# A change to a kernel

A Trainium2 kernel in raw Bass for eight cores. Each change is traced through the code before it is run; then its result is given, and at the end why.

## The inputs

From the reference program:

~~~python
D_MODEL = 1024
BATCH = 16
SEQ = 4096
DEPTH = 1
GRID_W = 64
CTX_LEN = 256
POOL_WIDTH = 512
POOL_WINDOWS = (2, 4, 8, 16)
POOL_GROUPS = len(POOL_WINDOWS)
POOL_GC = POOL_WIDTH // POOL_GROUPS
N_HEADS = 16
N_KV_HEADS = 4
GROUP = N_HEADS // N_KV_HEADS
HEAD_DIM = 64
ATTN_WIDTH = N_HEADS * HEAD_DIM
KV_WIDTH = N_KV_HEADS * HEAD_DIM
WINDOW = 128
Q_BLOCK = 128
ROPE_BASE = 10000.0
ROPE_AXIS_DIM = HEAD_DIM // 2
EPS = 1e-6
NEG_INF = -1e30
SPLITS = (POOL_WIDTH, POOL_WIDTH, ATTN_WIDTH, KV_WIDTH, KV_WIDTH, ATTN_WIDTH, 2 * D_MODEL)
IN_WIDTH = POOL_WIDTH * 2 + ATTN_WIDTH * 2 + KV_WIDTH * 2 + 2 * D_MODEL
K_OFF = 2 * POOL_WIDTH + ATTN_WIDTH
V_OFF = K_OFF + KV_WIDTH
kernel_name = "hybrid_pool_window_gqa_dit_block"
def setup_inputs(seed: int = 0) -> dict:
    key = jax.random.key(seed)
    ks = jax.random.split(key, 16)
    f32 = jnp.float32
    nrm = lambda k, shp, s: jax.random.normal(k, shp, f32) * s
    return {
        "x": nrm(ks[0], (BATCH, SEQ, D_MODEL), 1.0),
        "c": nrm(ks[1], (BATCH, D_MODEL), 1.0),
        "ctx": nrm(ks[2], (BATCH, CTX_LEN, D_MODEL), 1.0),
        "c_ctx": nrm(ks[3], (D_MODEL,), 1.0),
        "w_mod": nrm(ks[4], (DEPTH, D_MODEL, 3 * D_MODEL), 0.5 * D_MODEL ** -0.5),
        "b_mod": nrm(ks[5], (DEPTH, 3 * D_MODEL), 0.02),
        "norm_pre_g": 1.0 + nrm(ks[6], (DEPTH, D_MODEL), 0.05),
        "norm_post_g": 1.0 + nrm(ks[7], (DEPTH, D_MODEL), 0.05),
        "w_in": nrm(ks[8], (DEPTH, D_MODEL, IN_WIDTH), D_MODEL ** -0.5),
        "pool_w": nrm(ks[9], (DEPTH, POOL_GROUPS, POOL_GC, POOL_GC), POOL_GC ** -0.5),
        "pool_scale": 0.5 + nrm(ks[10], (DEPTH, POOL_WIDTH), 0.1),
        "sink": nrm(ks[11], (DEPTH, N_HEADS), 0.5),
        "w_branch_a": nrm(ks[12], (DEPTH, POOL_WIDTH, D_MODEL), POOL_WIDTH ** -0.5),
        "w_branch_b": nrm(ks[13], (DEPTH, ATTN_WIDTH, D_MODEL), ATTN_WIDTH ** -0.5),
        "w_out": nrm(ks[14], (DEPTH, D_MODEL, D_MODEL), D_MODEL ** -0.5),
    }
~~~

## The kernel

This version passes the check below. Parts that the changes do not touch are left out, as marked.

~~~python
import numpy as np
from contextlib import ExitStack
import concourse.bass as bass
import concourse.mybir as mybir
from concourse.ap import AP
from concourse.bass_utils import run_bass_kernel_spmd
F32 = mybir.dt.float32
BF16 = mybir.dt.bfloat16
AF = mybir.ActivationFunctionType
ALU = mybir.AluOpType
D = 1024
NCORES = 8
BPC = 2
CTX = 256
EPS = 1e-6
BIG = 3.0e38
NWB = 11
POOL_WINDOWS = (2, 4, 8, 16)
def rope_tables(L):
    nt = L // 128
    t = np.arange(L)
    freqs = (10000.0 ** (-np.arange(16, dtype=np.float64) / 16.0)).astype(np.float32)
    out = np.zeros((128, 2, L), np.float64)
    for a, pos in enumerate((t // 64, t % 64)):
        ang = (freqs[:, None] * pos.astype(np.float32)[None, :]).astype(np.float32).astype(np.float64)
        for g in range(4):
            out[32 * g + 16 * a:32 * g + 16 * a + 16, 0] = np.cos(ang)
            out[32 * g + 16 * a:32 * g + 16 * a + 16, 1] = np.sin(ang)
    return np.ascontiguousarray(out.reshape(128, 2, nt, 128).transpose(2, 0, 1, 3).reshape(nt, 128, 256).astype(np.float32))
def edge_tables():
    out = np.ones((2, 4, 8), np.float64)
    for g, w in enumerate(POOL_WINDOWS):
        h = w // 2
        for c in range(8):
            if c < h:
                out[0, g, c] = w / (c + h)
            back = 8 - c
            if back < h:
                out[1, g, c] = w / (back + h)
    return np.ascontiguousarray(np.broadcast_to(out.reshape(1, 64), (128, 64)).astype(np.float32))
def mask_tables():
    p = np.arange(128)[:, None]
    q = np.arange(128)[None, :]
    lo = p < 64
    m = np.zeros((128, 256), np.float32)
    m[:, 0:128] = np.where(np.where(lo, p <= q, q <= p), BIG, 0.0)
    m[:, 128:192] = np.where(lo & (q[:, 0:64] <= p), BIG, 0.0)
    m[:, 192:256] = np.where(~lo & (p <= q[:, 64:128]), BIG, 0.0)
    return m
SEMS = """
# ... lines 51 to 53 left out
sc_th trf_cp es_dn ctx_cp foldA_cp mgT_cp
k_mul q_mul msk_dn va_dn gb_dn ga_dn den_dn rec_dn yb_dn gA_dn gB_dn o_gn o_ev o_st n_ss md_dn ya_p ya_dn
sc_dn row_dn fin_dn end_dn wp_dn mdc_dn foldV_cp gt_dn ybT_cp
mh_dn sc0_dn sel_dn id_dn one_dn k_cmb q_cmb pl_op mg_dn n_rs o_rs xe_dn
c_ld bm_ld gp_ld sk_ld ed_ld gr_ld ps_ld pw_ld mk_ld xw_ld
wm0_ld wm1_ld wm2_ld wm3_ld wm4_ld wm5_ld
# ... lines 60 to 63 left out
def build_program(L):
    NT = L // 128
    TT = BPC * NT
    NR, NV, NH, NS = 4, 3, 4, 4
    FRONT = 3
    nc = bass.Bass("TRN2", target_bir_lowering=False, dynamic_dma_scratch_size=2048)
    def din(name, shape):
        return nc.dram_tensor(name, list(shape), F32, kind="ExternalInput").ap()
# ... lines 72 to 89 left out
    y_d = nc.dram_tensor("y", [BPC, L, D], F32, kind="ExternalOutput").ap()
    ggs_d = nc.dram_tensor("gg_scr", [BPC, D], F32, kind="ExternalOutput").ap()
    es = ExitStack()
    def view(t, off, dims):
        a = t[:]
        return AP(a.tensor, a.offset + off, [[a.ap[0][0], 128]] + [list(d) for d in dims])
    def pview(t, p0, pn, off, dims):
        a = t[p0:p0 + pn]
        return AP(a.tensor, a.offset + off, [[a.ap[0][0], pn]] + [list(d) for d in dims])
    def f32_at(t, off, dims):
        a = t[:].bitcast(F32)
        return AP(a.tensor, a.offset + off, [list(a.ap[0])] + [list(d) for d in dims])
    def bf_at(t, off, dims):
        a = t[:].bitcast(BF16)
        return AP(a.tensor, a.offset + off, [list(a.ap[0])] + [list(d) for d in dims])
    with es:
        S = {n: es.enter_context(nc.semaphore(n)) for n in SEMS}
        def sb(name, shape, dt):
            return es.enter_context(nc.sbuf_tensor("s_" + name, list(shape), dt))
        W = sb("W", [128, NWB, 8, 512], BF16)
# ... lines 110 to 122 left out
        vc = [sb(f"vc{i}", [128, 2, 4, 66], BF16) for i in range(2)]
        xs_ = [sb(f"xt{i}", [128, D], F32) for i in range(2)]
        xr = sb("xr", [128, D], F32)
        ropet = sb("ropet", [128, 2, 128], F32)
        xsb = sb("xsb", [128, D], BF16)
        hT = [sb(f"hT{i}", [128, 8, 128], BF16) for i in range(NH)]
        qT = [sb(f"qT{i}", [128, 2, 4, 128], BF16) for i in range(2)]
        scr = [sb(f"scr{i}", [128, 512], F32) for i in range(NS)]
        ub = sb("ub", [128, 512], F32)
        kTo = sb("kTo", [128, 2, 128], BF16)
        kTp = sb("kTp", [128, NV, 2, 128], BF16)
        Vr = [sb(f"Vr{i}", [128, 4, 66], BF16) for i in range(NV)]
        VA = sb("VA", [128, 4, 66], BF16)
        XW = NR * 128 + 16
# ... lines 137 to 143 left out
        PT = sb("PT", [128, 5, 4, 512], BF16)
# ... lines 145 to 147 left out
        ybT = sb("ybT", [128, 8, 128], BF16)
        mg = sb("mg", [128, D], BF16)
        mgT = sb("mgT", [128, 8, 128], BF16)
        small = sb("small", [128, 48], F32)
        pb = [es.enter_context(nc.psum_tensor(f"pb{i}", [128, 512], F32)) for i in range(8)]
        pbT = [t[:].bitcast(BF16) for t in pb]
        sinkb, cT, sc, mT, bmodT, gpreT = [xr[:, a:b] for a, b in ((0, 16), (16, 48), (48, 304), (304, 368), (368, 392), (392, 400))]
        scv = view(xr, 48, [[32, 8], [1, 4]])
        cTv = view(xr, 16, [[4, 8], [1, 4]])
        CT = [hTc, ybT[:]]
        STAGE = [f32_at(PT, 2048, [[1, D]]), f32_at(PT, 3072, [[1, D]]), f32_at(Wa, 0, [[1, D]]), f32_at(Wa, 1024, [[1, D]])]
        WM = [f32_at(wmf[0], 0, [[512, 8], [1, 512]]), f32_at(wmf[1], 0, [[512, 8], [1, 512]]),
              f32_at(W, 7 * 2048, [[512, 8], [1, 512]]), f32_at(W, 9 * 2048, [[512, 8], [1, 512]])]
        WM += WM[:2]
        def rope_at(t, x, n):
            if t in (1, 2):
                return f32_at(mgT, (t - 1) * 256 + x * 128, [[0, n], [1, 128]])
            return f32_at(ropet, x * 128, [[0, n], [1, 128]])
        def xpv(off, g0, ng, n):
            return view(xp, g0 * XW + off, [[XW, ng], [1, n]])
        def khalf(t, h):
            return ((t + 1 - h) % NV) * 256 + 64 * h
        SCB = [[0, 1, 2, 3], [6, 7, 0, 1], [5, 6, 7, 0], [3, 4, 5, 6], [1, 2, 3, 4]]
        BKV, BGM, BA, BO, BXA, BQ, BB, BPV, BGA, BGB = 4, [5, 2, 6, 2], [2, 7], [3, 4], 1, [7, 0], [5, 4], [0, 1, 3, 0], 5, [6, 7]
        BTX, BTY, BTM = 1, 3, 1
        BMOD, BFIN, BTRF, BCTX, BFOLD, BGATE = [0, 1, 4, 7], [2, 5, 0, 2], [3, 6, 1, 5, 0, 3], [3, 4, 2, 5], [6, 7, 0, 1, 2, 3, 4, 5], [0, 1]
        def bxa(t):
            return 2 if t == 1 else 7 if t == 0 else BXA
        def bkv(t):
            return 6 if t == 0 else BKV
        def ba(t, rd):
            return 3 if t == TT - 1 and rd == 0 else BA[rd]
        def bq(t, i):
            return [1, 4][i] if t == 0 else BQ[i]
        OWN, CTX0, NEAR, FAR, CTX1 = range(5)
        def ends(t):
            return t % NT == 0, t % NT == NT - 1
        def pl_cnt(t):
            return 4 * (t + 1) + sum(4 for u in range(t + 1) if u % NT in (0, NT - 1))
        ONES = [t for t in range(1, TT) if any(u >= 0 and u % NT in (0, NT - 1) and (u - 1) % NV == t % NV and u < t <= u + 2 for u in (t - 1, t - 2))]
        ONES = [t for t in ONES if (t - 2) % NT in (0, NT - 1)]
        def one_cnt(t):
            return 5 + sum(1 for u in ONES if u <= t)
        def xe_cnt(t):
            return sum((1 if u % NR == NR - 1 and (u + 1) % NT else 0) + (1 if u % NR == 0 else 0) for u in range(t + 1))
        def pe_program(pe):
            def tok(out, h, blk, c0, n):
                for k in range(8):
                    ins = pe.matmul(out=out, lhsT=h[:, k, :], rhs=W[:, blk, k, c0:c0 + n], start=(k == 0), stop=(k == 7))
                return ins
            def feat(bank, h, blk, nch, first=None):
                for c in range(nch):
                    for k in range(8):
                        if first is not None and c == 0:
                            pe.wait_ge(S["md_dn"], first + k + 1)
                        ins = pe.matmul(out=bank[:, c * 128:(c + 1) * 128], lhsT=W[:, blk, k, c * 128:(c + 1) * 128], rhs=h[:, k, :], start=(k == 0), stop=(k == 7))
                return ins
            def turn(out, src, ks=range(8)):
                for k in ks:
                    ins = pe.transpose(out=out[:, k * 128:(k + 1) * 128], in_=src[:, k * 128:(k + 1) * 128], identity=ident[:])
                return ins
            def mod_mm(blk):
                bank = pb[BMOD[blk] if blk < 4 else BGATE[blk - 4]]
                for k in range(8):
                    for j in range(4):
                        ins = pe.matmul(out=bank[32 * j:32 * j + 32, 0:128], lhsT=sc[:, k * 32:(k + 1) * 32], rhs=WM[blk][:, k, j * 128:(j + 1) * 128],
                                        start=(k == 0), stop=(k == 7))
                return ins
            def fin(blk):
                pe.wait_ge(S["row_dn"], blk + 1)
                pe.matmul(out=pb[BFIN[blk]][:, blk * 16:(blk + 1) * 16], lhsT=scr[blk % 2][:, 0:128], rhs=view(sel, 0, [[1, 16]]),
                          start=True, stop=True).then_inc(S["fin_mm"], 1)
            def turn_front(i, n):
                pe.wait_ge(S["n_sc"], n + 1)
                turn(pbT[BTRF[i]], xsb).then_inc(S["trf_mm"], 1)
            def ctx_kv(i, j):
                pe.wait_ge(S["mdc_dn"], 8 * (i + 1))
                h = CT[j]
                bank = pb[BCTX[i]]
                feat(bank, h, 0, 2)
                tok(bank[:, 256:512], h, 0, 256, 256).then_inc(S["ctx_mm"], 1)
            def kv(t):
                h = hT[t % NH]
                if t > 1:
                    pe.wait_ge(S["md_dn"], 8 * (t + 1))
                bank = pb[bkv(t)]
                feat(bank, h, 0, 2, first=8 * t if t < 2 else None)
                tok(bank[:, 256:512], h, 0, 256, 256).then_inc(S["kv_mm"], 1)
            def xa(t):
                feat(pb[bxa(t)], hT[t % NH], 1, 4).then_inc(S["xa_mm"], 1)
            def q(t, i):
                feat(pb[bq(t, i)], hT[t % NH], 2 + i, 4).then_inc(S["q_mm"], 1)
            def gb(t, i):
                tok(pb[BGB[i]][:], hT[t % NH], 4 + i, 0, 512).then_inc(S["gb_mm"], 1)
            def ga(t):
                feat(pb[BGA], hT[t % NH], 6, 4).then_inc(S["ga_mm"], 1)
            def gm(t, i):
                tok(pb[BGM[i]][:], hT[t % NH], 7 + i, 0, 512).then_inc(S["gm_mm"], 1)
            def A(t, rd):
                if rd == 0:
                    pe.wait_ge(S["ya_dn"], t + 1)
                for k in range(4):
                    ins = pe.matmul(out=pb[ba(t, rd)][:], lhsT=ya[:, k * 128:(k + 1) * 128], rhs=Wa[:, k, rd * 512:(rd + 1) * 512], start=(k == 0), stop=(k == 3))
                ins.then_inc(S["A_mm"], 1)
            def B(t, rd):
                if rd == 0 and t < FRONT:
                    pe.wait_ge(S["ybT_cp"], t + 1)
                elif rd == 0:
                    pe.wait_ge(S["ybT_tr"], 16 * (t - FRONT + 1))
                for k in range(8):
                    ins = pe.matmul(out=pb[BB[rd]][:], lhsT=ybT[:, k, :], rhs=Wb[:, k, rd * 512:(rd + 1) * 512], start=(k == 0), stop=(k == 7))
                ins.then_inc(S["B_mm"], 1)
            def out(t, nb, bank, src):
                for k in range(8):
                    ins = pe.matmul(out=pb[bank][:], lhsT=src[:, k, :], rhs=Wo[:, k, nb * 512:(nb + 1) * 512], start=(k == 0), stop=(k == 7))
                ins.then_inc(S["o_mm"], 1)
            def scores(p, v):
# ... lines 265 to 268 left out
                for x in range(2):
                    for g in range(4):
                        bank = pb[SCB[v][g]]
                        halves = None
                        if v == FAR:
                            halves = [(khalf((prev, nxt)[h], h), 64 * h, [[128, 4], [1, 64]], 256) for h in range(2)]
                        elif v == NEAR and (first or last):
                            halves = [(khalf((nxt, prev)[h], h), 0, [[1, 512]], 512) for h in range(2)]
                        if halves:
# ... lines 278 to 280 left out
                        else:
                            if v == OWN:
                                lk = pview(kTo, 32 * g, 32, x * 128, [[1, 128]])
                            elif v == NEAR:
                                lk = pview(kTp, 32 * g, 32, khalf(nxt, 0) + x * 128, [[1, 128]])
                            else:
# ... lines 287 to 290 left out
            def pv(p, g):
                b = (p // NT) % 2
                pe.wait_ge(S["ex_dn"], 20 * p + 16 + g + 1)
                bank = pb[BPV[g]]
                vals = [pview(Vr[p % NV], 0, 128, g * 66, [[1, 65]]), pview(vc[b], 0, 128, g * 66, [[1, 65]]), pview(VA, 0, 128, g * 66, [[1, 65]]),
                        pview(Vr[(p - 1) % NV], 0, 128, g * 66, [[1, 65]]), pview(vc[b], 0, 128, (4 + g) * 66, [[1, 65]])]
                for r in range(4):
                    for v in range(5):
                        ins = pe.matmul(out=bank[:, r * 128:r * 128 + 65], lhsT=PT[:, v, g, r * 128:(r + 1) * 128], rhs=vals[v], start=(v == 0), stop=(v == 4))
                ins.then_inc(S["pv_mm"], 1)
# ... lines 301 to 327 left out
            for k in range(8):
                if k == 0:
                    pe.wait_ge(S["trf_cp"], 2)
                elif k == 1:
                    pe.wait_ge(S["row_dn"], 4)
                elif k == 2:
                    pe.wait_ge(S["fin_dn"], 3)
                elif k == 3:
                    pe.wait_ge(S["trf_cp"], 3)
                elif k == 4:
                    pe.wait_ge(S["fin_dn"], 4)
                elif k == 5:
                    pe.wait_ge(S["ctx_cp"], 2)
                elif k == 6:
                    pe.wait_ge(S["ctx_cp"], 4)
                else:
                    pe.wait_ge(S["trf_cp"], 4)
                for g in range(4):
                    ins = pe.matmul(out=pb[BFOLD[k]][:, g * 128:(g + 1) * 128], lhsT=view(PT, g * 1024 + k * 128, [[1, 128]]), rhs=mg[:, g * 128:(g + 1) * 128],
                                    start=True, stop=True)
                ins.then_inc(S["fold_mm"], 1)
# ... lines 349 to 374 left out
            for p in range(TT):
# ... lines 376 to 380 left out
                else:
# ... lines 382 to 388 left out
                    if p <= 2 and p + 1 < TT:
                        pe.wait_ge(S["md_dn"], 8 * (p + 2))
                pe.wait_ge(S["q_cmb"], 2 * (p + 1))
                pe.wait_ge(S["k_cmb"], 4 * (p + 1))
                scores(p, OWN)
                if P:
                    if p == 0:
                        pe.wait_ge(S["q_mul"], 4)
                    elif p >= 2:
                        pe.wait_ge(S["gB_dn"], 2 * (p - 1))
                    kv(p + 1)
# ... lines 400 to 439 left out
                if G:
                    pe.wait_ge(S["gA_dn"], 2 * (p - 1) + 1)
                    if p == 1:
                        pe.wait_ge(S["w8_ld"], 16)
                    gm(p - 1, 1)
                if O:
                    pe.wait_ge(S["o_gn"], 2 * (p - 2) + 2)
                elif P:
                    pe.wait_ge(S["v_cp"], p + 2)
                    pe.wait_ge(S["k_mul"], p + 2)
# ... lines 450 to 505 left out
                if p in (1, 2):
                    if p == 1:
                        pe.wait_ge(S["md_dn"], 8 * 4)
                    pe.wait_ge(S["mg_dn"], 2 * p)
                    turn(pbT[BTM], mg).then_inc(S["tmg_mm"], 1)
                if P:
                    if G:
                        pe.wait_ge(S["gA_dn"], 2 * (p - 1) + 2)
                    gb(p + 1, 1)
            t = TT - 1
# ... lines 516 to 519 left out
            pe.wait_ge(S["yb_dn"], 4 * TT)
            pe.wait_ge(S["gA_dn"], 2 * t)
            A(t, 0)
            pe.wait_ge(S["gB_dn"], 2 * t)
# ... lines 524 to 529 left out
            B(t, 1)
            pe.wait_ge(S["mg_dn"], 2 * t + 1)
            turn(pbT[0], mg, range(4)).then_inc(S["tmg_mm"], 1)
            pe.wait_ge(S["mgT_tr"], 16 * (t - 1 - FRONT + 2))
            out(t - 1, 0, 3, mgT)
            out(t - 1, 1, 1, mgT)
            pe.wait_ge(S["mg_dn"], 2 * t + 2)
            pe.wait_ge(S["mgT_cp"], 3)
            turn(pbT[0], mg, range(4, 8)).then_inc(S["tmg_mm"], 1)
            pe.wait_ge(S["mgT_cp"], 4)
            out(t, 0, 5, hT[TT % NH])
            out(t, 1, 6, hT[TT % NH])
        def act_program(act):
            def n_sq(n, src):
                act.activation(out=xsb[:], in_=src, func=AF.Square, accum_out=small[:, 0:1]).then_inc(S["n_sq"], 1)
            def n_sc(n, src):
                act.wait_ge(S["n_rs"], n + 1)
                act.activation(out=xsb[:], in_=src, func=AF.Copy, scale=small[:, 2:3]).then_inc(S["n_sc"], 1)
            def turn_front(i, dst):
                act.wait_ge(S["trf_mm"], i + 1)
                act.activation(out=AP(dst.tensor, dst.offset, [list(dst.ap[0]), [1, D]]), in_=pbT[BTRF[i]], func=AF.Copy).then_inc(S["trf_cp"], 1)
            def ctx_kv(i, b, j):
                act.wait_ge(S["ctx_mm"], i + 1)
                act.activation(out=vc[b][:, j, :, 0:64], in_=view(pb[BCTX[i]], 256, [[64, 4], [1, 64]]), func=AF.Copy).then_inc(S["ctx_cp"], 1)
                act.activation(out=kTc[b][:, :, j * 128:(j + 1) * 128], in_=view(pb[BCTX[i]], 0, [[128, 2], [1, 128]]), func=AF.Copy).then_inc(S["ctx_cp"], 1)
            def v(t):
                act.wait_ge(S["kv_mm"], t + 1)
                act.activation(out=Vr[t % NV][:, :, 0:64], in_=view(pb[bkv(t)], 256, [[64, 4], [1, 64]]), func=AF.Copy).then_inc(S["v_cp"], 1)
            def xa(t):
                act.wait_ge(S["xa_mm"], t + 1)
                if t >= 4:
                    act.wait_ge(S["pl_op"], pl_cnt(t - 3))
                act.activation(out=xpv(8 + (t % NR) * 128, 0, 4, 128), in_=view(pb[bxa(t)], 0, [[128, 4], [1, 128]]), func=AF.Copy).then_inc(S["xp_cp"], 1)
            def ex(p, v):
                for g in range(4):
                    act.wait_ge(S["sc_mm"], 20 * p + 4 * v + g + 1)
                    bank = pb[SCB[v][g]]
                    if v == FAR:
                        act.activation(out=view(PT, (v * 4 + g) * 512, [[128, 4], [1, 64]]), in_=view(bank, 0, [[64, 4], [1, 64]]), func=AF.Exp, scale=0.125).then_inc(S["ex_dn"], 1)
                    else:
                        act.activation(out=PT[:, v, g, :], in_=bank[:], func=AF.Exp, scale=0.125).then_inc(S["ex_dn"], 1)
            def tanh(dst, bank):
                return act.activation(out=dst, in_=pb[bank][:], func=AF.Tanh, scale=0.5)
            def gb(t, i):
                act.wait_ge(S["gb_mm"], 2 * t + i + 1)
                if i == 1:
                    act.wait_ge(S["gb_dn"], 2 * t + 1)
                elif t >= 1:
                    act.wait_ge(S["ga_dn"], t)
                tanh(ttmp[:], BGB[i]).then_inc(S["gb_th"], 1)
            def gm(t, i):
                act.wait_ge(S["gm_mm"], 4 * t + i + 1)
                if i >= 2:
                    act.wait_ge(S["gA_dn"] if i == 2 else S["gB_dn"], 2 * t + 1)
                elif t >= 1:
                    act.wait_ge(S["gA_dn"] if i == 0 else S["gB_dn"], 2 * t)
                tanh(Tm[i % 2][:], BGM[i]).then_inc(S["gm_th"], 1)
            def o_sq(t, nb, bank):
                act.wait_ge(S["o_mm"], 2 * t + nb + 1)
                if nb == 0:
                    act.wait_ge(S["gb_dn"], 2 * min(t + 2, TT - 1) + 2)
                    if t >= 1:
                        act.wait_ge(S["o_st"], t)
                act.wait_ge(S["o_sq"], 2 * t + nb) if t or nb else None
                act.activation(out=ttmp[:], in_=pb[bank][:], func=AF.Square, accum_out=small[:, 3 + nb:4 + nb]).then_inc(S["o_sq"], 1)
            act.wait_ge(S["c_ld"], 16)
            act.wait_ge(S["sc0_dn"], 1)
            act.activation(out=scv, in_=cTv, func=AF.Tanh, scale=0.5).then_inc(S["sc_th"], 1)
            act.wait_ge(S["x0_ld"], 16)
            n_sq(0, xs_[0][:])
            n_sc(0, xs_[0][:])
            turn_front(0, hTc)
            act.wait_ge(S["x1_ld"], 16)
            n_sq(1, xs_[1][:])
            n_sc(1, xs_[1][:])
            turn_front(1, ybT[:])
            act.wait_ge(S["st0_ld"], 16)
# ... lines 607 to 635 left out
            for p in range(TT):
# ... lines 637 to 656 left out
                if N2:
                    t = p + 2
                    act.wait_ge(S["x0_ld"] if t % 2 == 0 else S["x1_ld"], 16 * (t // 2 + 1))
                    if t - 1 > FRONT:
                        act.wait_ge(S["hT_tr"], 16 * (t - 1 - FRONT))
                    elif t > 2:
                        act.wait_ge(S["trx_mm"], t - 2)
                    else:
                        act.wait_ge(S["trf_mm"], 6)
                    n_sq(t + 4, xs_[t % 2][:])
                ex(p, CTX1)
                if N2:
                    n_sc(p + 6, xs_[p % 2][:])
                if G:
                    gm(p - 1, 2)
# ... lines 672 to 704 left out
        def dve_program(dve):
            def n_ss(n):
                dve.wait_ge(S["n_sq"], n + 1)
                dve.tensor_scalar_add(out=small[:, 1:2], in0=small[:, 0:1], scalar1=float(D * EPS)).then_inc(S["n_ss"], 1)
            def row(blk):
                dve.wait_ge(S["mod_mm"], blk + 1)
                if blk >= 2:
                    dve.wait_ge(S["fin_mm"], blk - 1)
                dve.tensor_copy(out=scr[blk % 2][:, 0:128], in_=pb[BMOD[blk]][:, 0:128]).then_inc(S["row_dn"], 1)
            def fin(blk):
                dve.wait_ge(S["fin_mm"], blk + 1)
                if blk == 0:
                    dve.wait_ge(S["bm_ld"], 16)
                dve.tensor_tensor(out=view(xr, 304 + blk * 16, [[4, 4], [1, 4]]), in0=view(pb[BFIN[blk]], blk * 16, [[4, 4], [1, 4]]),
                                  in1=view(xr, 368 + blk * 4, [[1, 4], [0, 4]]), op=ALU.add).then_inc(S["fin_dn"], 1)
            def modulate(dst, src, j, sem, ks=range(8)):
                for k in ks:
                    dve.tensor_scalar(out=dst[:, k, :], in0=src(k), scalar1=gs[:, k * 4 + j:k * 4 + j + 1], scalar2=sh[:, k * 4 + j:k * 4 + j + 1],
                                      op0=ALU.mult, op1=ALU.add).then_inc(S[sem], 1)
            def mod_ctx(i, j):
                h = CT[j]
                dve.wait_ge(S["trf_cp"], [1, 2, 5, 6][i])
                modulate(h, lambda k: h[:, k, :], 2, "mdc_dn")
            def kmul(t):
                s = scr[1]
                dve.wait_ge(S["v_cp"], t + 1)
                if t in (1, 2):
                    dve.wait_ge(S["rope1_ld"] if t == 1 else S["rope2_ld"], 16)
                else:
                    dve.wait_ge(S["rope_ld"], 16 * max(1, t - 1))
                if t >= 1:
                    dve.wait_ge(S["q_cmb"], 2 * t)
                bank = pb[bkv(t)]
                dve.tensor_tensor(out=view(s, 0, [[128, 2], [1, 128]]), in0=view(bank, 0, [[128, 2], [1, 128]]), in1=rope_at(t, 0, 2), op=ALU.mult)
                dve.tensor_tensor(out=view(s, 256, [[128, 2], [1, 128]]), in0=view(bank, 128, [[-128, 2], [1, 128]]), in1=rope_at(t, 1, 2), op=ALU.mult).then_inc(S["k_mul"], 1)
            def qmul(t, bank, s, x):
                dve.tensor_tensor(out=view(s, 0, [[128, 4], [1, 128]]), in0=view(pb[bank], 0, [[128, 4], [1, 128]]), in1=rope_at(t, x, 4), op=ALU.mult).then_inc(S["q_mul"], 1)
            def q0(t):
                dve.wait_ge(S["q_mm"], 2 * t + 1)
                if t >= 3:
                    dve.wait_ge(S["mg_dn"], 2 * (t - 2))
                qmul(t, bq(t, 0), scr[0], 0)
                dve.wait_ge(S["k_cmb"], 4 * (t + 1))
                qmul(t, bq(t, 0), scr[1], 1)
            def q1(t):
                dve.wait_ge(S["q_mm"], 2 * t + 2)
                if t >= 3:
                    dve.wait_ge(S["o_ev"], 2 * (t - 2))
                qmul(t, bq(t, 1), scr[2], 1)
                qmul(t, bq(t, 1), scr[3], 0)
            def V_edges(p):
                first, last = ends(p)
                o = (p - 1) % NV
                prev, nxt = Vr[o], Vr[(p + 1) % NV]
                if p >= 1:
                    dve.wait_ge(S["pv_mm"], 4 * p)
                dve.wait_ge(S["one_dn"], one_cnt(min(p + 1, TT - 1)))
                dve.wait_ge(S["v_cp"], min(p + 2, TT))
                def part(t, h):
                    return pview(t, 64 * h, 64, 0, [[1, 264]])
                if first:
                    dve.memset(part(VA, 1), 0.0).then_inc(S["va_dn"], 1)
                else:
                    dve.tensor_copy(out=part(VA, 1), in_=part(prev, 1)).then_inc(S["va_dn"], 1)
                if last:
                    dve.memset(part(VA, 0), 0.0)
                else:
                    dve.tensor_copy(out=part(VA, 0), in_=part(nxt, 0))
                if first:
                    dve.memset(part(prev, 0), 0.0)
                dve.wait_ge(S["va_dn"], 2 * p + 1)
                if last:
                    dve.memset(part(prev, 1), 0.0).then_inc(S["va_dn"], 1)
                else:
                    dve.tensor_copy(out=part(prev, 1), in_=part(nxt, 1)).then_inc(S["va_dn"], 1)
            def mask(v, hh, co, ci, cm, n):
                o = (v * 4 + 2 * hh) * 512
                dve.tensor_tensor(out=view(PT, o + co, [[128, 8], [1, n]]), in0=view(PT, o + ci, [[128, 8], [1, n]]),
                                  in1=view(maskb, cm, [[0, 8], [1, n]]), op=ALU.min).then_inc(S["msk_dn"], 1)
            def gate(tm, bank, dst):
                return dve.scalar_tensor_tensor(out=dst[:], in0=Tm[tm][:], scalar=1.0, in1=pb[bank][:], op0=ALU.add, op1=ALU.mult)
            def gA(t, rd):
                dve.wait_ge(S["A_mm"], 2 * t + rd + 1)
                dve.wait_ge(S["gm_th"], 4 * t + 2 * rd + 1)
                if t or rd:
                    dve.wait_ge(S["mg_dn"], 2 * t + rd)
                gate(0, ba(t, rd), ub).then_inc(S["gA_dn"], 1)
            def gB(t, rd):
                dve.wait_ge(S["B_mm"], 2 * t + rd + 1)
                dve.wait_ge(S["gm_th"], 4 * t + 2 * rd + 2)
                if rd == 0:
                    dve.wait_ge(S["q_cmb"], 2 * min(t + 3, TT))
                gate(1, BB[rd], scr[0] if rd == 0 else scr[2]).then_inc(S["gB_dn"], 1)
            def gain(t, nb, bank, s):
                dve.wait_ge(S["o_sq"], 2 * t + nb + 1)
                if t % NT == 0 and nb == 0:
                    dve.wait_ge(S["gg_ld"], 16 * (t // NT + 1))
                if t < TT - 1 and nb == 0:
                    dve.wait_ge(S["q_cmb"], 2 * min(t + 3, TT))
                if t >= 1 and nb == 0:
                    dve.wait_ge(S["mg_dn"], 2 * t)
                dve.tensor_tensor(out=s[:], in0=pb[bank][:], in1=gg[:, nb * 512:(nb + 1) * 512], op=ALU.mult).then_inc(S["o_gn"], 1)
            def o_st(t):
                dve.wait_ge(S["o_sq"], 2 * t + 2)
                dve.scalar_tensor_tensor(out=small[:, 5:6], in0=small[:, 3:4], scalar=float(D * 16.0 * EPS), in1=small[:, 4:5], op0=ALU.add, op1=ALU.add).then_inc(S["o_st"], 1)
            def o_ev(t, nb, s, dst):
                dve.scalar_tensor_tensor(out=dst[:, nb * 512:(nb + 1) * 512], in0=s[:], scalar=small[:, 6:7], in1=dst[:, nb * 512:(nb + 1) * 512],
                                         op0=ALU.mult, op1=ALU.add).then_inc(S["o_ev"], 1)
            def pv(p, g):
                dve.wait_ge(S["pv_mm"], 4 * p + g + 1)
                ob = pb[BPV[g]]
                dn, rc = 8 + 4 * g, 24 + 4 * g
                dve.tensor_tensor(out=small[:, dn:dn + 4], in0=view(ob, 64, [[128, 4]]), in1=esink[:, 4 * g:4 * g + 4], op=ALU.add).then_inc(S["den_dn"], 1)
                dve.wait_ge(S["den_dn"], 4 * p + g + 1)
                dve.reciprocal(out=small[:, rc:rc + 4], in_=small[:, dn:dn + 4]).then_inc(S["rec_dn"], 1)
                dve.wait_ge(S["rec_dn"], 4 * p + g + 1)
                for r in range(4):
                    co = (4 * g + r) * 64
                    ins = dve.scalar_tensor_tensor(out=yb[:, co:co + 64], in0=ob[:, r * 128:r * 128 + 64], scalar=small[:, rc + r:rc + r + 1], in1=Gb[:, co:co + 64],
                                                   op0=ALU.mult, op1=ALU.mult)
                ins.then_inc(S["yb_dn"], 1)
            def silu(dst, bank):
                return dve.scalar_tensor_tensor(out=dst, in0=ttmp[:], scalar=1.0, in1=pb[bank][:], op0=ALU.add, op1=ALU.mult)
            def gb(t, i):
                dve.wait_ge(S["gb_th"], 2 * t + i + 1)
                if t >= 1:
                    dve.wait_ge(S["yb_dn"], 4 * (t - 1) + 2 * (i + 1))
                silu(Gb[:, i * 512:(i + 1) * 512], BGB[i]).then_inc(S["gb_dn"], 1)
            def gate_row(h):
                o, s = sA[:, h, 0:128], S["gt_dn"]
                dve.wait_ge(S["gate_mm"], h + 1)
                if h == 0:
                    dve.wait_ge(S["gr_ld"], 16)
                dve.tensor_tensor(out=o, in0=pb[BGATE[h]][:, 0:128], in1=ub[:, h * 128:(h + 1) * 128], op=ALU.add).then_inc(s, 1)
                dve.wait_ge(S["gt_dn"], 2 * h + 1)
                dve.scalar_tensor_tensor(out=o, in0=o, scalar=32.0, in1=ub[:, 256 + h * 128:384 + h * 128], op0=ALU.mult, op1=ALU.mult).then_inc(s, 1)
            dve.wait_ge(S["sc_th"], 1)
            dve.scalar_tensor_tensor(out=scv, in0=scv, scalar=1.0, in1=cTv, op0=ALU.add, op1=ALU.mult).then_inc(S["sc_dn"], 1)
            dve.wait_ge(S["sc_dn"], 1)
            dve.tensor_scalar_mul(out=scv, in0=scv, scalar1=0.5).then_inc(S["sc_dn"], 1)
            row(0)
            n_ss(0)
            fin(0)
            row(1)
            n_ss(1)
            fin(1)
            row(2)
            n_ss(2)
            fin(2)
            row(3)
            n_ss(3)
            fin(3)
            dve.wait_ge(S["fin_dn"], 4)
            dve.wait_ge(S["gp_ld"], 16)
            dve.tensor_copy(out=sh[:], in_=mT[:, 0:32])
            dve.scalar_tensor_tensor(out=view(gs, 0, [[4, 8], [1, 4]]), in0=view(xr, 304 + 32, [[4, 8], [1, 4]]), scalar=1.0,
                                     in1=view(xr, 392, [[1, 8], [0, 4]]), op0=ALU.add, op1=ALU.mult).then_inc(S["end_dn"], 1)
            dve.wait_ge(S["end_dn"], 1)
            dve.tensor_scalar_mul(out=gs[:], in0=gs[:], scalar1=32.0).then_inc(S["end_dn"], 1)
            dve.wait_ge(S["ps_ld"], 16)
            dve.wait_ge(S["pw_ld"], 16)
            for g in range(4):
                ins = dve.scalar_tensor_tensor(out=mg[:, g * 128:(g + 1) * 128], in0=scr[3][:, g * 128:(g + 1) * 128], scalar=-1.0 / POOL_WINDOWS[g],
                                               in1=scr[2][:, g * 128:(g + 1) * 128], op0=ALU.mult, op1=ALU.mult)
            ins.then_inc(S["wp_dn"], 1)
            dve.wait_ge(S["end_dn"], 2)
            mod_ctx(0, 0)
# ... lines 872 to 890 left out
            for p in range(TT):
# ... lines 892 to 897 left out
                if O:
                    gain(p - 2, 0, BO[0], scr[2])
                    gain(p - 2, 1, BO[1], scr[3])
                    o_st(p - 2)
                for hh in range(2):
# ... lines 903 to 905 left out
                    mask(NEAR, hh, 0, 0, 0, 128)
                if O:
                    dve.wait_ge(S["o_rs"], p - 1)
                    dve.wait_ge(S["xr_ld"], 16 * (p - 1))
                    o_ev(p - 2, 0, scr[2], xr)
                    o_ev(p - 2, 1, scr[3], xr)
                for hh in range(2):
                    dve.wait_ge(S["ex_dn"], 20 * p + 14 + 2 * hh)
                    mask(FAR, hh, 64, 0, 192, 64)
                    dve.wait_ge(S["msk_dn"], 6 * p + 3 + 2 * hh)
                    mask(FAR, hh, 0, 0, 128, 64)
                if P:
                    q0(p + 1)
                if N2:
                    n_ss(p + 6)
                if P:
                    q1(p + 1)
                if G:
                    gB(p - 1, 0)
                    gA(p - 1, 1)
                if p == 0:
                    dve.wait_ge(S["es_dn"], 1)
                elif p > FRONT:
                    dve.wait_ge(S["ybT_tr"], 16 * (p - FRONT))
                else:
                    dve.wait_ge(S["tyb_mm"], p)
                dve.wait_ge(S["gb_dn"], 2 * p + 2)
                for g in range(4):
                    pv(p, g)
                if G and p > 1:
                    gB(p - 1, 1)
                j = (p + 2) // NT
                if N2 and p + 2 > FRONT:
                    h = hT[(p + 2) % NH]
                    src = lambda k: h[:, k, :]
                    dve.wait_ge(S["hT_tr"], 16 * (p + 2 - FRONT))
                elif N2:
                    h = hT[(p + 2) % NH]
                    src = lambda k: pbT[BTX][:, k * 128:(k + 1) * 128]
                    dve.wait_ge(S["trx_mm"], p + 1)
                if N2:
                    modulate(h, src, j, "md_dn", range(4))
                dve.wait_ge(S["ga_th"], p + 1)
                if G:
                    dve.wait_ge(S["ya_dn"], p)
                silu(Ga[:], BGA).then_inc(S["ga_dn"], 1)
                if N2:
                    modulate(h, src, j, "md_dn", range(4, 6))
                if P:
                    gb(p + 1, 0)
                if p == 1:
                    gB(0, 1)
                if p < FRONT:
                    dve.wait_ge(S["tyb_mm"], p + 1)
                    dve.tensor_copy(out=view(ybT, 0, [[1, 1024]]), in_=pbT[BTY]).then_inc(S["ybT_cp"], 1)
                if N2:
                    modulate(h, src, j, "md_dn", range(6, 8))
                if P:
                    gb(p + 1, 1)
                dve.wait_ge(S["pl_op"], pl_cnt(p))
                if G:
                    dve.wait_ge(S["A_mm"], 2 * p)
                sums = [view(sA, 7, [[1, 128]]), view(sB, 6, [[1, 128]]), view(sA, 2 * 142 + 4, [[1, 128]]), view(sB, 2 * 140, [[1, 128]])]
                for g in range(4):
                    ins = dve.scalar_tensor_tensor(out=ya[:, g * 128:(g + 1) * 128], in0=xpv(8 + (p % NR) * 128, g, 1, 128), scalar=float(POOL_WINDOWS[g]), in1=sums[g],
                                                   op0=ALU.mult, op1=ALU.subtract)
                ins.then_inc(S["ya_p"], 1)
                dve.wait_ge(S["ya_p"], p + 1)
                dve.wait_ge(S["ga_dn"], p + 1)
                dve.tensor_tensor(out=ya[:], in0=ya[:], in1=Ga[:], op=ALU.mult).then_inc(S["ya_dn"], 1)
            t = TT - 1
            gA(t, 0)
            gB(t, 0)
            gA(t, 1)
            gB(t, 1)
            gain(t - 1, 0, 3, scr[3])
            gain(t - 1, 1, 1, scr[1])
            o_st(t - 1)
            dve.wait_ge(S["mg_dn"], 2 * TT)
            gain(t, 0, 5, scr[2])
            dve.wait_ge(S["o_rs"], t)
            dve.wait_ge(S["xr_ld"], 16 * t)
            o_ev(t - 1, 0, scr[3], xr)
            o_ev(t - 1, 1, scr[1], xr)
            o_st(t)
            gain(t, 1, 6, scr[0])
            dve.wait_ge(S["o_rs"], TT)
            dve.wait_ge(S["o_gn"], 2 * TT)
            o_ev(t, 0, scr[2], xs_[t % 2])
            o_ev(t, 1, scr[0], xs_[t % 2])
        def pool_program(pool):
            def cast(dst, src, sem):
                pool.dma_start(out=dst, in_=src).then_inc(S[sem], 16)
            def load_w(blk):
                cast(view(W, blk * 4096, [[1, 4096]]), win_d[blk], f"w{blk}_ld")
            def n_rs(n):
                pool.wait_ge(S["n_ss"], n + 1)
                pool.tensor_tensor(out=small[:, 2:3], in0=small[:, 1:2], in1=mh[:], op=ALU.pow).then_inc(S["n_rs"], 1)
            def o_rs(t):
                pool.wait_ge(S["o_st"], t + 1)
                pool.tensor_tensor(out=small[:, 6:7], in0=small[:, 5:6], in1=mh[:], op=ALU.pow).then_inc(S["o_rs"], 1)
            def kcomb(t):
                s = scr[1]
                if t in ONES:
                    pool.wait_ge(S["pv_mm"], 4 * (t - 1))
                    pool.memset(Vr[t % NV][:, :, 64:66], 1.0).then_inc(S["one_dn"], 1)
                pool.wait_ge(S["k_mul"], t + 1)
                o0, o1 = khalf(t, 0), khalf(t, 1)
                if t >= 2:
                    pool.wait_ge(S["sc_mm"], 20 * (t - 1))
                for x in range(2):
                    pool.tensor_tensor(out=view(kTp, o0 + x * 128, [[o1 - o0, 2], [1, 64]]), in0=view(s, x * 128, [[64, 2], [1, 64]]),
                                       in1=view(s, 256 + x * 128, [[64, 2], [1, 64]]), op=(ALU.subtract if x == 0 else ALU.add)).then_inc(S["k_cmb"], 1)
                if t >= 1:
                    pool.wait_ge(S["sc_mm"], 20 * (t - 1) + 4)
                for x in range(2):
                    pool.tensor_tensor(out=kTo[:, x, :], in0=s[:, x * 128:(x + 1) * 128], in1=s[:, 256 + x * 128:384 + x * 128],
                                       op=(ALU.subtract if x == 0 else ALU.add)).then_inc(S["k_cmb"], 1)
            def qcomb(t):
                qq = qT[t % 2]
                if t >= 2:
                    pool.wait_ge(S["sc_mm"], 20 * (t - 1))
                pool.wait_ge(S["q_mul"], 4 * t + 3)
                pool.tensor_tensor(out=view(qq, 0, [[1, 512]]), in0=scr[0][:], in1=scr[2][:], op=ALU.subtract).then_inc(S["q_cmb"], 1)
                pool.wait_ge(S["q_mul"], 4 * t + 4)
                pool.tensor_tensor(out=view(qq, 512, [[1, 512]]), in0=scr[1][:], in1=scr[3][:], op=ALU.add).then_inc(S["q_cmb"], 1)
            def xedge(t):
                r = t % NR
                if r == NR - 1 and (t + 1) % NT:
                    pool.wait_ge(S["xp_cp"], t + 1)
                    if t >= 4:
                        pool.wait_ge(S["pl_op"], pl_cnt(t - 3))
                    pool.tensor_copy(out=xpv(0, 0, 4, 8), in_=xpv(NR * 128, 0, 4, 8)).then_inc(S["xe_dn"], 1)
                if r == 0:
                    if t >= 4:
                        pool.wait_ge(S["pl_op"], pl_cnt(t - 2))
                    if t % NT:
                        pool.wait_ge(S["xp_cp"], t + 1)
                        pool.tensor_copy(out=xpv(8 + NR * 128, 0, 4, 8), in_=xpv(8, 0, 4, 8)).then_inc(S["xe_dn"], 1)
                    else:
                        pool.memset(xpv(0, 0, 4, 8), 0.0).then_inc(S["xe_dn"], 1)
            def merge(t, rd):
                pool.wait_ge(S["gB_dn"], 2 * t + rd + 1)
                if rd == 0 and t >= FRONT:
                    pool.wait_ge(S["mgT_tr"], 16 * (t - 1 - FRONT + 2))
                elif rd == 0 and t >= 1:
                    pool.wait_ge(S["tmg_mm"], t)
                pool.tensor_tensor(out=mg[:, rd * 512:(rd + 1) * 512], in0=ub[:], in1=(scr[0] if rd == 0 else scr[2])[:], op=ALU.add).then_inc(S["mg_dn"], 1)
            def sums(p):
                first, last = ends(p)
                r = p % NR
                o = 8 + r * 128
                n = pl_cnt(p - 1) if p else 0
                if last:
                    pool.memset(xpv(8 + NR * 128, 0, 4, 8), 0.0).then_inc(S["xe_dn"], 1)
                pool.wait_ge(S["xp_cp"], min(p + 2, TT))
                pool.wait_ge(S["xe_dn"], xe_dn_at(p))
                if p == 0:
                    pool.wait_ge(S["ggs_st"], 128)
                else:
                    pool.wait_ge(S["ya_p"], p)
                def av(g0, ng, off, w):
                    return view(sA, g0 * 142 + off, [[142, ng], [1, w]])
                def bv(g0, ng, off, w):
                    return view(sB, (g0 - 1) * 140 + off, [[140, ng], [1, w]])
                pool.tensor_tensor(out=av(0, 4, 0, 142), in0=xpv(o - 8, 0, 4, 142), in1=xpv(o - 7, 0, 4, 142), op=ALU.add).then_inc(S["pl_op"], 1)
                pool.wait_ge(S["pl_op"], n + 1)
                pool.tensor_tensor(out=bv(1, 3, 0, 140), in0=av(1, 3, 0, 140), in1=av(1, 3, 2, 140), op=ALU.add).then_inc(S["pl_op"], 1)
                pool.wait_ge(S["pl_op"], n + 2)
                pool.tensor_tensor(out=av(2, 2, 0, 136), in0=bv(2, 2, 0, 136), in1=bv(2, 2, 4, 136), op=ALU.add).then_inc(S["pl_op"], 1)
                pool.wait_ge(S["pl_op"], n + 3)
                pool.tensor_tensor(out=bv(3, 1, 0, 128), in0=av(3, 1, 0, 128), in1=av(3, 1, 8, 128), op=ALU.add).then_inc(S["pl_op"], 1)
                if first or last:
                    c0 = 0 if first else 120
                    ends_at = [av(0, 1, 7 + c0, 8), bv(1, 1, 6 + c0, 8), av(2, 1, 4 + c0, 8), bv(3, 1, c0, 8)]
                    pool.wait_ge(S["pl_op"], n + 4)
                    if p == 0:
                        pool.wait_ge(S["ed_ld"], 16)
                    for g in range(4):
                        pool.tensor_tensor(out=ends_at[g], in0=ends_at[g], in1=view(edge, ((0 if first else 1) * 4 + g) * 8, [[8, 1], [1, 8]]), op=ALU.mult).then_inc(S["pl_op"], 1)
            def xe_dn_at(p):
                return xe_cnt(min(p + 1, TT - 1)) + sum(1 for u in range(p + 1) if u % NT == NT - 1)
            pool.memset(mh[:], -0.5).then_inc(S["mh_dn"], 1)
            pool.memset(sc, 0.0).then_inc(S["sc0_dn"], 1)
            pool.memset(sel[:], 0.0).then_inc(S["mh_dn"], 1)
            pool.wait_ge(S["mh_dn"], 2)
            pool.affine_select(out=sel[:], in_=sel[:], pattern=[[-32, 4], [-1, 4]], compare_op=ALU.not_equal, fill=1.0, base=0, channel_multiplier=1).then_inc(S["sel_dn"], 1)
            pool.memset(ident[:], 0.0).then_inc(S["mh_dn"], 1)
            pool.wait_ge(S["mh_dn"], 3)
            pool.affine_select(out=ident[:], in_=ident[:], pattern=[[-1, 128]], compare_op=ALU.not_equal, fill=1.0, base=0, channel_multiplier=1).then_inc(S["id_dn"], 1)
            for j in range(NV):
                pool.memset(Vr[j][:, :, 64:66], 1.0).then_inc(S["one_dn"], 1)
            for j in range(BPC):
                pool.memset(vc[j][:, :, :, 64:66], 1.0).then_inc(S["one_dn"], 1)
            pool.wait_ge(S["wm2_ld"], 16)
            load_w(0)
            cast(view(PT, 0, [[1, 4096]]), wxa_d, "xw_ld")
            load_w(2)
            load_w(3)
            for n in range(4):
                n_rs(n)
            pool.wait_ge(S["mod_mm"], 1)
            pool.dma_start(out=view(wmf[0], 0, [[1, 4096]]), in_=wmod_d[4]).then_inc(S["wm4_ld"], 16)
            pool.wait_ge(S["mod_mm"], 2)
            pool.dma_start(out=view(wmf[1], 0, [[1, 4096]]), in_=wmod_d[5]).then_inc(S["wm5_ld"], 16)
            load_w(4)
            load_w(5)
            load_w(6)
            cast(view(maskb, 0, [[1, 256]]), mask_d, "mk_ld")
            kcomb(0)
            n_rs(4)
            xedge(0)
            n_rs(5)
            qcomb(0)
            pool.wait_ge(S["mod_mm"], 3)
            load_w(7)
            pool.wait_ge(S["n_sc"], 6)
            cast(view(Wa, 0, [[1, 4096]]), wa_d, "wa_ld")
            load_w(8)
            pool.wait_ge(S["gate_mm"], 1)
            cast(bf_at(wmf[0], 0, [[1, 8192]]), wb_d, "wb_ld")
            pool.wait_ge(S["mod_mm"], 4)
            load_w(9)
# ... lines 1129 to 1152 left out
        def sp_program(sp):
            def ld(dst, src, sem):
                sp.dma_start(out=dst, in_=src).then_inc(S[sem], 16)
            def x_at(t):
                return x_d[t // NT, (t % NT) * 128:(t % NT + 1) * 128, :]
            def load_x(t):
                ld(xs_[t % 2][:], x_at(t), "x0_ld" if t % 2 == 0 else "x1_ld")
            ld(cT, cT_d, "c_ld")
            ld(view(wmf[0], 0, [[1, 4096]]), wmod_d[0], "wm0_ld")
# ... lines 1162 to 1164 left out
            for j in range(2):
                ld(xs_[j][:], ctx_d[0, j * 128:(j + 1) * 128, :], f"x{j}_ld")
            ld(f32_at(W, 9 * 2048, [[1, 4096]]), wmod_d[3], "wm3_ld")
            ld(gpreT, gpreT_d, "gp_ld")
            for i in range(2):
                ld(STAGE[i], x_at(i), f"st{i}_ld")
            ld(scr[2][:], pscale_d.partition_broadcast(128), "ps_ld")
            ld(scr[3][:], poolw_d, "pw_ld")
            ld(f32_at(ropet, 0, [[1, 256]]), rope_d[0], "rope_ld")
            for t in (1, 2):
                ld(f32_at(mgT, (t - 1) * 256, [[1, 256]]), rope_d[t % NT], f"rope{t}_ld")
            ld(sinkb, sink_d.partition_broadcast(128), "sk_ld")
            ld(view(edge, 0, [[1, 64]]), edge_d, "ed_ld")
            ld(ub[:], grow_d, "gr_ld")
            sp.wait_ge(S["w0_ld"], 16)
            for j in range(2):
# ... lines 1181 to 1189 left out
            for p in range(TT):
# ... lines 1191 to 1194 left out
                if O:
                    if p >= 3:
                        sp.wait_ge(S["y_st"], 16 * (p - 2))
                    ld(xr[:], x_at(p - 2), "xr_ld")
                if O and (p - 1) % NT == 0:
                    sp.wait_ge(S["o_gn"], 2 * (p - 1))
                    ld(gg[:], ggs_d[1:2, :].partition_broadcast(128), "gg_ld")
                if O:
                    sp.wait_ge(S["o_ev"], 2 * (p - 1))
                    ld(y_d[(p - 2) // NT, ((p - 2) % NT) * 128:((p - 2) % NT + 1) * 128, :], xr[:], "y_st")
                if 1 <= p and N2:
                    sp.wait_ge(S["q_mul"], 4 * (p + 2))
# ... lines 1207 to 1214 left out
                if p >= FRONT:
                    sp.wait_ge(S["yb_dn"], 4 * (p + 1))
                    sp.wait_ge(S["B_mm"], 2 * p)
                    sp.dma_start(out=ybT[:], in_=yb[:], transpose=True).then_inc(S["ybT_tr"], 16)
                    sp.wait_ge(S["mg_dn"], 2 * p)
                    sp.wait_ge(S["o_mm"], 2 * (p - 1))
                    sp.dma_start(out=mgT[:], in_=mg[:], transpose=True).then_inc(S["mgT_tr"], 16)
            t = TT - 1
            sp.wait_ge(S["y_st"], 16 * (t - 1))
            ld(xr[:], x_at(t - 1), "xr_ld")
            sp.wait_ge(S["o_ev"], 2 * t)
            ld(y_d[(t - 1) // NT, ((t - 1) % NT) * 128:((t - 1) % NT + 1) * 128, :], xr[:], "y_st")
            for nb in range(2):
                sp.wait_ge(S["o_ev"], 2 * t + nb + 1)
                ld(y_d[t // NT, (t % NT) * 128:(t % NT + 1) * 128, nb * 512:(nb + 1) * 512], xs_[t % 2][:, nb * 512:(nb + 1) * 512], "yl_st")
            sp.wait_ge(S["y_st"], 16 * t)
            sp.wait_ge(S["yl_st"], 32)
# ... lines 1232 to 1241 left out
    def split_halves(a, nr):
        a = a.reshape(D, 4, nr, 2, 2, 16)
        return a.transpose(0, 4, 2, 1, 3, 5).reshape(D, -1)
# ... lines 1245 to 1254 left out
    def blocks(a):
        n = a.shape[1] // 512
        return f(a.reshape(8, 128, n, 512).transpose(2, 1, 0, 3).reshape(n, 128, 4096))
    def rows(a):
        return f(a.reshape(-1, 128, a.shape[1]).transpose(1, 0, 2).reshape(128, -1))
    def gate_rows(b, g):
        return f(np.concatenate([np.repeat(v.reshape(2, 4, 1, 128)[h], 32, axis=1).reshape(128, 128) for v in (b, g) for h in range(2)], axis=1))
# ... lines 1262 to 1280 left out
_PROGRAMS = {}
# ... lines 1282 to 1292 left out
    for core in range(NCORES):
# ... lines 1294 to 1309 left out
def kernel(**inputs):
    return kernel_impl(**inputs)
~~~

## The check

Each version is built for the chip and then run in the instruction-level simulator with its race detector on. The run must end, and the outputs must be finite and agree with the reference within bounds. A version can fail by a data race, a semaphore race, a deadlock, NaN or inf, wrong values, a read of memory that it has not written, or a refusal by the build. The simulator fills memory that was never written with NaN and refuses most reads of bytes that still belong to an earlier tile. The race detector takes semaphore waits and drains, with what follows from them, as order. Queue order serves between TensorE's matmuls and transposes, except in the row-tile case below; on another engine it does not order a compute instruction's write after an earlier compute instruction's read, whatever the distance. It also counts as data races, when nothing orders them, two engines on one PSUM bank and 32-partition quadrant, reads included; two matmuls from different row tiles of one tiling mode into one bank and quadrant; and two Pool instructions in which different Q7 cores both read or both write the same 16 partitions, the cores being counted from each operand's start partition. A wait on an engine's compute instruction covers its earlier compute instructions. Most reads of SBUF or PSUM bytes last written under another tensor's name are refused, padding included.

## Change 1, to the kernel above

~~~diff
--- before.py
+++ after.py
@@ -786,14 +786,16 @@
             def gA(t, rd):
                 dve.wait_ge(S["A_mm"], 2 * t + rd + 1)
                 dve.wait_ge(S["gm_th"], 4 * t + 2 * rd + 1)
-                if t or rd:
-                    dve.wait_ge(S["mg_dn"], 2 * t + rd)
-                gate(0, ba(t, rd), ub).then_inc(S["gA_dn"], 1)
+                if rd:
+                    dve.wait_ge(S["q_cmb"], 2 * min(t + 3, TT))
+                elif t:
+                    dve.wait_ge(S["mg_dn"], 2 * t)
+                gate(0, ba(t, rd), scr[3] if rd else ub).then_inc(S["gA_dn"], 1)
             def gB(t, rd):
                 dve.wait_ge(S["B_mm"], 2 * t + rd + 1)
                 dve.wait_ge(S["gm_th"], 4 * t + 2 * rd + 2)
                 if rd == 0:
-                    dve.wait_ge(S["q_cmb"], 2 * min(t + 3, TT))
+                    dve.wait_ge(S["q_cmb"], min(2 * t + 5, 2 * TT))
                 gate(1, BB[rd], scr[0] if rd == 0 else scr[2]).then_inc(S["gB_dn"], 1)
             def gain(t, nb, bank, s):
                 dve.wait_ge(S["o_sq"], 2 * t + nb + 1)
@@ -1050,7 +1052,7 @@
                     pool.wait_ge(S["mgT_tr"], 16 * (t - 1 - FRONT + 2))
                 elif rd == 0 and t >= 1:
                     pool.wait_ge(S["tmg_mm"], t)
-                pool.tensor_tensor(out=mg[:, rd * 512:(rd + 1) * 512], in0=ub[:], in1=(scr[0] if rd == 0 else scr[2])[:], op=ALU.add).then_inc(S["mg_dn"], 1)
+                pool.tensor_tensor(out=mg[:, rd * 512:(rd + 1) * 512], in0=(scr[3] if rd else ub)[:], in1=(scr[2] if rd else scr[0])[:], op=ALU.add).then_inc(S["mg_dn"], 1)
             def sums(p):
                 first, last = ends(p)
                 r = p % NR
~~~

### Trace

1. The hunks.
- `gA`: for `rd` 1 the output moves from `ub` to `scr[3]`, and its wait changes from `mg_dn` 2t+1 to `q_cmb` 2·min(t+3, TT). For `rd` 0 it keeps `ub` and `mg_dn` 2t.
- `gB`: the `rd` 0 wait on `q_cmb` drops to min(2t+5, 2·TT). Output stays `scr[0]`, then `scr[2]`.
- `merge`: for `rd` 1 the first input becomes `scr[3]`. For `rd` 0 it stays `ub` + `scr[0]`.

2. Legality. `scr[3]` is an SBUF [128, 512] F32 tile, like `ub`. VectorE writes it and Pool reads it, so no PSUM operand reaches Pool, which the Trainium skill's PSUM page forbids. No space is added.

3. Is the lowered `gB` wait enough? `qcomb(t)` increments `q_cmb` twice, after `scr[0]`−`scr[2]` and after `scr[1]`+`scr[3]`. In trip p, `gB(p-1, 0)` follows `q0(p+1)` and `q1(p+1)`, and tile p+1's first combine brings the count to 2(p+1)+1 = 2p+3. With t = p−1 the wait is 2t+5 = 2p+3. That first combine is the reader of `scr[0]` and also of `scr[2]`, which `gB(t, 1)` overwrites later. At t = TT−3 it is 2TT−1, tile TT−1's first combine. From t = TT−2 the clamp gives 2TT. Closed.

4. Does `gA(t, 1)` overwrite a live q product? The other reader of `scr[3]` is the second combine, which ends at 2(p+2) = 2(t+3). For t = 0, p = 1 the wait is 6, covering tiles 0 to 2. The wait in `gA` covers it exactly. The old `gB` waited for the same value just before, so this wait adds no new cycle.

5. Does Pool see `scr[3]` before merging it? `merge(t, 1)` waits `gB_dn` 2t+2. In the loop `gA(p-1, 1)` precedes `gB(p-1, 1)`, and the tail has the same order. A wait on an engine's compute instruction covers its earlier compute instructions, so the new read follows the new write.

6. What did the removed `mg_dn` 2t+1 protect? It kept `gA(t, 1)` from overwriting `ub` under `merge(t, 0)`. Now only `gA(t+1, 0)` rewrites `ub`, after `mg_dn` 2(t+1). For `scr[0]`, `q0(t)` from t = 3 waits `mg_dn` 2(t−2), and in the tail `gA(TT-1, 0)` waits 2(TT−1). Closed.

7. In the loop, `gain(p-2, 1, BO[1], scr[3])` writes the same tile after `merge(p-2, 1)` reads it. Is that ordered? The preceding `gain(p-2, 0, ...)` waits `o_sq` 2(p−2)+1, hence `o_mm` of tile p−2. That product reads `mgT`, made from the complete `mg` row: sp waits `mg_dn` 2p before the DMA transpose for tile p−1, and the early transposes on PE wait `mg_dn` 2p likewise. So the merge is done. `q1(p+1)` comes after that gain and after `o_ev` 2(p−1).

8. Trip p = TT−1 has no `q1`. Can `gA(TT-2, 1)` overwrite `scr[3]` under `o_ev(TT-3, 1)`? Queue order does not cover a VectorE write after a read. However, the FAR masks come after `o_ev`, and VectorE waits `msk_dn` 6p+3, met by the first FAR mask. That covers the earlier `o_ev`. Closed.

9. The tail, t = TT−1: `gA(t, 1)` writes `scr[3]`, `gB(t, 1)` writes `scr[2]`, then `gain(t - 1, 0, 3, scr[3])` overwrites `scr[3]`. Its reader on Pool, `merge(t, 1)`, finishes at `mg_dn` 2TT. The gain waits `o_sq` 2(TT−2)+1, `q_cmb` 2TT and `mg_dn` only 2(TT−2). The explicit `dve.wait_ge(S["mg_dn"], 2 * TT)` stands after both gains of t−1.

10. Does the path through `o_sq` help here, as in step 7? It leads to `out(t - 1, 0, 3, mgT)`. Before it PE waits `mg_dn` 2t+1, which is `merge(t, 0)`, and the transpose of tile t−1. PE waits `mg_dn` 2t+2 only after both `out(t - 1, ...)`. Hence no printed line orders the gain after the last merge. The ACT tail is left out. A copy of the second `mgT` half there ahead of `o_sq(t-1, 0)` would order it, but no printed line shows one.

11. The old code used `scr[3]` and `scr[1]` for these two gains while the merge read `ub` and `scr[2]`, so there was no overlap. The second gain's `scr[1]` remains free of the merge.

12. The body of the loop closes. The forecast is a data race in the tail between `gain(TT-2, 0, 3, scr[3])` on VectorE and `merge(TT-1, 1)` on Pool reading `scr[3]`. Wrong values could follow, but the detector would report the unordered pair first. The remaining doubt is the unseen ACT tail.

Verdict before the run: it fails with a data race (chance of passing: 8 in 100).

### Result

The version failed with a data race.

~~~text
RaceCondition: Single-core race (core 0)
WRITE(s_scr3) without proper synchronization with prior op READ(s_scr3) which is Pool instruction #981, but this WRITE is only synchronized with Pool instructions through #980.
Prior Instruction I-16737 :  PL TensorTensor out=[dt.bfloat16@s_mg_set+512:[[1024, 128], [1, 512]]] in=[dt.float32@s_scr3_set:[[512, 128], [1, 512]], dt.float32@s_scr2_set:[[512, 128], [1, 512]]] op=AluOpType.add  update:S[mg_dn]++1
Current Instruction I-14576 : DVE TensorTensor out=[dt.float32@s_scr3_set:[[512, 128], [1, 512]]] in=[dt.float32@pb3_set:[[512, 128], [1, 512]], dt.float32@s_gg_set:[[1024, 128], [1, 512]]] op=AluOpType.mult  update:S[o_gn]++1
~~~

## Trying a fix

Steps 9 and 10 found it: the DVE write from `pb3` and `gg` is `gain(t - 1, 0, 3, scr[3])`, the prior read, Pool #981, is `merge(TT-1, 1)`, and `mg_dn` 2·TT is awaited two gains too late. That wait must come first.

~~~diff
--- before.py
+++ after.py
@@ -981,8 +981,8 @@
             gA(t, 1)
             gB(t, 1)
+            dve.wait_ge(S["mg_dn"], 2 * TT)
             gain(t - 1, 0, 3, scr[3])
             gain(t - 1, 1, 1, scr[1])
             o_st(t - 1)
-            dve.wait_ge(S["mg_dn"], 2 * TT)
             gain(t, 0, 5, scr[2])
             dve.wait_ge(S["o_rs"], t)
~~~

The moved wait puts both Pool merges of the last tile before the first gain and still covers the later gains. `merge(TT-1, 1)` needs `gB_dn` 2·TT, already issued by VectorE. The new risk is a deadlock if Pool put `o_rs(TT-2)` before that merge; the gain is ordered after #980, so #980 cannot depend on it, which makes this unlikely. No count or space changes. Chance of passing: 93 in 100.

The patched version passed the check.

The run confirms that the earlier wait orders the first gain after the last merge, with no deadlock; the patched version was not run on a chip. It cures the race and keeps the whole change. It gives up the overlap of `merge(TT-1, 1)` with both gains and `o_st(t - 1)`, though only the first gain needed the order. Putting that gain in `ub`, free after `mg_dn` 2t+1, is another place to mend, not run. The deadlock forecast weighs a left-out Pool tail.

## Why change 1 failed

The rule is the check's: VectorE's write must be ordered after Pool's earlier read of the same tile by semaphore waits or drains, directly or by what follows from them. In the kernel before the change the last merge read `ub` and `scr[2]`, so `scr[3]` was free for the tail's first gain.

On a chip the hazard is real: the Trainium skill's overview says engines are unsynchronized and unsynced access to the same memory is a hazard. If the gain overtook the add, the last tile's merged second half would be wrong. That was not run.

The trace in hindsight. The forecast was right, with the right cause. Steps 9 and 10 decided it: beside the gain's own `mg_dn` wait, the earlier 2(TT−1) in `gA(TT-1, 0)` does not reach the last merge either. The counts of step 3 recompute: 2(p+1)+1 = 2p+3 = 2t+5 for t = p−1, and 2TT−1 at t = TT−3. Step 10 left open whether the left-out ACT tail orders the pair; the message settles that it does not. The pass of the patched version bears the cause out.

To carry over. When a cross-engine read moves to another scratch buffer, list every later writer of that buffer, the epilogue's included, and check that its waits cover the new reader's count, directly or through what another engine waited for, not only the loop's.
